# A change to a kernel

A Trainium2 kernel in raw Bass. Each change is traced through the code before it is run; then its result is given, and at the end why.

## The inputs

From the reference program:

~~~python
D_MODEL = 2048
BATCH = 1
SEQ = 256
DEPTH = 2
CHUNK = 64
N_MIXERS = 4
HEAD_DIM = 128
MIX_HEADS = D_MODEL // HEAD_DIM
DIFF_QK_DIM = HEAD_DIM // 2
Q_BLOCK = 128
N_BUCKETS = 32
BUCKET_MAX_DIST = 128
GMLP_WIDTH = D_MODEL
GMLP_BLOCK = 128
GMLP_GROUPS = MIX_HEADS
SWA_WINDOW = 128
SWA_WINDOW_CHUNKS = SWA_WINDOW // CHUNK
SWA_KV_HEADS = MIX_HEADS // 4
SSM_WIDTH = D_MODEL // 2
SSM_GROUP = 16
SSM_GROUPS = SSM_WIDTH // SSM_GROUP
SSM_STATE = 64
MEM_LEN = 256
MEM_HEADS = 4
MEM_WIDTH = MEM_HEADS * HEAD_DIM
FFN_HIDDEN = ((8 * D_MODEL // 3 + 255) // 256) * 256
A_PROJ = 2 * MIX_HEADS * 2 * DIFF_QK_DIM + MIX_HEADS * HEAD_DIM
A_OUT = MIX_HEADS * HEAD_DIM
B_PROJ = 2 * GMLP_WIDTH
B_OUT = GMLP_WIDTH
C_PROJ = (MIX_HEADS + 2 * SWA_KV_HEADS) * HEAD_DIM
C_OUT = MIX_HEADS * HEAD_DIM
D_PROJ = SSM_WIDTH
D_OUT = SSM_WIDTH
EPS = 1e-6
kernel_name = 'hybrid_chunk_causal_trunk'
~~~

The reference program's inputs, by name, type and shape:

~~~text
x: float32 [1, 256, 2048]
mem: float32 [1, 256, 2048]
rel_bias: float32 [32, 16]
norm_mix_g: float32 [2, 2048]
norm_mem_g: float32 [2, 2048]
norm_ffn_g: float32 [2, 2048]
mem_w_kv: float32 [2, 2048, 1024]
mem_q_norm_g: float32 [2, 128]
mem_k_norm_g: float32 [2, 128]
ffn_w_gate: float32 [2, 2048, 5632]
ffn_w_up: float32 [2, 2048, 5632]
ffn_w_down: float32 [2, 5632, 2048]
a_w_in: float32 [1, 2048, 6656]
a_w_out: float32 [1, 2560, 2048]
a_q_norm_g: float32 [1, 64]
a_k_norm_g: float32 [1, 64]
a_lambda_q1: float32 [1, 64]
a_lambda_k1: float32 [1, 64]
a_lambda_q2: float32 [1, 64]
a_lambda_k2: float32 [1, 64]
a_subln_g: float32 [1, 128]
b_w_in: float32 [1, 2048, 4608]
b_w_out: float32 [1, 2560, 2048]
b_ln_g: float32 [1, 2048]
b_ln_b: float32 [1, 2048]
b_w_s: float32 [1, 16, 128, 128]
b_b_s: float32 [1, 16, 128]
c_w_in: float32 [0, 2048, 3584]
c_w_out: float32 [0, 2560, 2048]
c_q_norm_g: float32 [0, 128]
c_k_norm_g: float32 [0, 128]
c_sinks: float32 [0, 16]
d_w_in: float32 [0, 2048, 1536]
d_w_out: float32 [0, 1536, 2048]
d_lambda_re: float32 [0, 64, 64]
d_lambda_im: float32 [0, 64, 64]
d_log_dt: float32 [0, 64]
d_B_re: float32 [0, 64, 64, 16]
d_B_im: float32 [0, 64, 64, 16]
d_C_re: float32 [0, 64, 16, 64]
d_C_im: float32 [0, 64, 16, 64]
d_D: float32 [0, 64, 16]
d_glu_w: float32 [0, 1024, 2048]
d_glu_b: float32 [0, 2048]
~~~

## The kernel

This version passes the check below. Parts that the changes do not touch are left out, as marked.

~~~python
# ... lines 1 to 3 stand in the diff
import concourse.bass as bass
from concourse import mybir
F32 = mybir.dt.float32
F32R = mybir.dt.float32r
ALU = mybir.AluOpType
ACT = mybir.ActivationFunctionType
AX = mybir.AxisListType
P = 128
D = 2048
SEQ = 256
TOK = SEQ // P
MEM = 256
BLOCK = 512
KT = D // P
# ... lines 18 to 21 left out
FFN = 5632
FT = FFN // P
OT = (D + MEM_HEADS * HD) // P
CHUNK_KT = 2
RING = 4
QT = D // BLOCK
HPB = BLOCK // HD
# ... lines 29 to 35 left out
IN_CHUNKS = KT // CHUNK_KT
OUT_CHUNKS = OT // CHUNK_KT
DOWN_CHUNKS = FT // CHUNK_KT
PAIRS = FFN // BLOCK
A_XQ = 3 * QT
B_XQ = 2 * QT
ROW_MEM, ROW_MIX, ROW_FFN = 0, 2 * KT, 4 * KT
# ... lines 43 to 62 left out
AHEAD = 3
HOOK = 4
CROSS_HOOK = 7
class Plan:
    def __init__(self, units, sevens=(), tail=0):
        self.units, self.sevens = units, sevens
        self.seq = [(u, g) for u in range(units - tail) for g in range(2)]
        self.seq += [(u, g) for g in range(2) for u in range(units - tail, units)]
        self.first = tuple(2 * u for u in sevens)
        self.second = tuple(2 * u + 1 for u in sevens)
        self.after = tuple(2 * u + 2 for u in sevens)
GATE_UP, GATE_UP_FIRST = Plan(IN_CHUNKS, (2, 4, 6)), Plan(IN_CHUNKS, (4, 6))
GATE_UP_LATE, GATE_UP_LAST = Plan(IN_CHUNKS, (2, 6)), Plan(IN_CHUNKS)
LATE = (FT - 4 * HPB) // HPB + 1
GATE_UP_PARTS = tuple(u // 2 for u in GATE_UP.sevens)
MIX_PLACE = {2: 2, 4: 0, 6: 1}
MIX_SPLIT = (4, 6, 2)
GATE_HOOK = 3
PAIR_CHUNKS = 2 * IN_CHUNKS
# ... lines 82 to 87 stand in the diff
DOWN_DONE_T = DOWN_DONE + 2
TURN_PAIRS = 2
APPLY = 2
PIECES = KT // CHUNK_KT
WARMING = (5, 5)
CATCH_UP = (6, 7)
CROSS_UNITS = [(2 * pair, t) for t in range(TOK) for pair in range(MEM_HEADS // 2)]
# ... lines 95 to 100 left out
def unit_steps(at, count, every, transpose_at, output_at):
    def unit(offset):
        n = (at - offset) // every
        return n if (at - offset) % every == 0 and 0 <= n < count else None
# ... lines 105 to 119 left out
def bucket_runs():
    b = t5_bucket(np.arange(REL - 1) - (2 * P - 1))
    runs, start = [], 0
    for r in range(1, REL):
        if r == REL - 1 or b[r] != b[start]:
            runs.append((int(b[start]), start, r))
            start = r
    return runs
class Tally:
    def __init__(self, per_turn):
        self.n = {k: 0 for k in per_turn}
        self.per_turn, self.turn = per_turn, None
    def add(self, name, by=1):
        self.n[name] += by
    def at(self, name, more=0):
        n = self.n[name] + more
        if self.turn is None or self.per_turn[name] == 0:
            return n
        return self.turn * self.per_turn[name] + n
    def enter(self, turn):
        self.turn, self.before = turn, dict(self.n)
    def leave(self, turns):
        for k, per in self.per_turn.items():
            assert self.n[k] - self.before[k] in (0, per), (k, self.n[k] - self.before[k])
            if self.n[k] == self.before[k]:
                continue
            self.n[k] += (turns - 1) * per
        self.turn = None
def trunk(nc, x, mem, rel_bias, norm_mix_g, norm_mem_g, norm_ffn_g, mem_w_kv, mem_q_norm_g,
# ... lines 149 to 152 left out
    with ctx:
        sem = lambda name: ctx.enter_context(nc.semaphore(name))
        sb = lambda name, shape, dt=F32: ctx.enter_context(nc.sbuf_tensor(name, shape, dt))
        x_res = sb("x_res", [P, TOK, D])
        raw = sb("raw", [P, RING, CHUNK_KT, BLOCK])
        w_hi = sb("w_hi", [P, RING, CHUNK_KT, BLOCK], F32R)
        w_lo = sb("w_lo", [P, RING, CHUNK_KT, BLOCK], F32R)
# ... lines 160 to 237 left out
        def buffers(pair):
            if pair >= LATE:
                return [gate_up_sums[0]] * len(GATE_UP_LATE.sevens)
            if pair == 0:
                return [gate_up_sums[1], gate_up_sums[0]]
            return [gate_up_sums[(pair + i) % 2] for i in range(len(GATE_UP.sevens))]
        def plan_of(pair):
            return GATE_UP_FIRST if pair == 0 else GATE_UP if pair < LATE else GATE_UP_LATE if pair < PAIRS - 1 else GATE_UP_LAST
# ... lines 246 to 260 left out
        raw_loaded = [sem(f"raw_loaded{s}") for s in range(RING)]
        hi_ready = sem("hi_ready")
        chunk_split = sem("chunk_split")
# ... lines 264 to 281 left out
        sums = sem("sums")
# ... lines 283 to 290 left out
        step = sem("step")
# ... lines 292 to 305 left out
        first_token_done = sem("first_token_done")
        weights_summed = sem("weights_summed")
        sums_hi = sem("sums_hi")
        sums_split = sem("sums_split")
        sums_used = sem("sums_used")
# ... lines 311 to 323 stand in the diff
        def ring_place(tally):
            n = tally.n["chunk"]
            ring_turn = n // RING
            if tally.turn is not None:
                ring_turn = tally.turn * (tally.per_turn["chunk"] // RING) + ring_turn
            return ring_turn, n % RING
# ... lines 330 to 336 left out
        def pair_banks(pair, first, last):
            sets = [(first, first + 1, O_BANKS, O_BANKS + 1), (last, last + 1, T_BANKS, T_BANKS + 1)]
            return sets[pair % 2], sets[1 - pair % 2]
# ... lines 340 to 343 left out
        def columns(j):
            return slice(j * BLOCK, (j + 1) * BLOCK)
        STREAM_GAIN = (ROW_FFN, ROW_MIX + KT, ROW_FFN + KT)
        ROOTS = [(TOK, N_MEM), (TOK * HPB, None), (TOK, N_MIX0), (TOK * HPB, None), (TOK * HPB, None)]
        for group in range(QT):
            if group >= 2:
                ROOTS.append((TOK * HPB, None))
            ROOTS += [(TOK * BLOCK // QK, None)] * 2
        ROOTS += [(TOK * HPB, None)] * 2
        ROOTS += [(TOK, N_FFN0), (TOK, N_MIX1), (TOK * HPB, None), (TOK, N_LN), (TOK, N_FFN1)]
        GIVEN = {norm: q + 1 for q, (_, norm) in enumerate(ROOTS) if norm is not None}
# ... lines 355 to 357 left out
        def layer_steps(layer, b, cross_step, diff_step):
            if b in ((2, 3), (3, 4))[layer]:
                return (lambda c: cross_step(IN_CHUNKS * (b - 2 - layer) + c)) if cross_step else None, CROSS_HOOK
            if layer == 0 and b >= 4:
                group, third = divmod(b - 4, 3)
                return (lambda c: diff_step(group, IN_CHUNKS * third + c)), DIFF_HOOKS[third]
# ... lines 364 to 368 left out
                return [("outputs", (b - 7) // 3)]
            return []
        SPARE_BLOCK = ("stream", 2)
        DOWN_LAST = ("stream", 2 * QT - 1)
        block = ctx.enter_context(nc.Block())
# ... lines 374 to 386 stand in the diff
                for c in chunks:
                    load(ktiles(w), c * CHUNK_KT, b * BLOCK)
            mem_t = mem[0].rearrange("(t p) n -> p t n", p=P)
            def load_memory(i):
                part = slice(i * CHUNK_KT * P, (i + 1) * CHUNK_KT * P)
                sp.dma_start(side[:, :, part], mem_t[:, :, part]).then_inc(mem_loaded[i], 16)
# ... lines 393 to 397 left out
            for row, count, source in ((ROW_MIX, 2 * KT, norm_mix_g.rearrange("l (k p) -> (l k) p", p=P)),
# ... lines 399 to 401 left out
                sp.dma_start(table[row:row + count, :], source).then_inc(table_loaded, 16)
            for i in range(2):
                part = slice(i * QK, (i + 1) * QK)
                sp.dma_start(table[ROW_AQ:ROW_AQ + 1, part], a_q_norm_g).then_inc(table_loaded, 16)
                sp.dma_start(table[ROW_AK:ROW_AK + 1, part], a_k_norm_g).then_inc(table_loaded, 16)
            for layer in range(2):
                for b in range(2):
                    load_block(mem_w_kv[layer], b, range(PIECES - 2 if (layer, b) == (0, 0) else 0, IN_CHUNKS))
            for layer, (w_in, w_out, blocks) in enumerate(((a_w_in, a_w_out, A_BLOCKS), (b_w_in, b_w_out, B_BLOCKS))):
                for _, _, b in blocks:
                    load_block(w_in[0], b, range(IN_CHUNKS))
                if layer == 0:
                    for b, c in TAIL_CHUNKS + END_CHUNKS:
# ... lines 415 to 426 stand in the diff
        @block.tensor
        def _(pe):
            tally = Tally(per_turn(TURN_PAIRS))
# ... lines 430 to 439 stand in the diff
                    pe.wait_ge(T_free, c + 1)
                steps = [(a, t) for a in range(CHUNK_KT) for t in range(TOK)]
                if token_first:
                    steps.sort(key=lambda at: at[1])
                for a, t in steps:
                    k = order[c] * CHUNK_KT + a
                    rows = slice(t * P, (t + 1) * P)
                    o = bank[outs[t]][:, :]
                    nc.tensor.matmul(o, hi[:, k, rows], w_hi[:, slot, a, :], start=(first and a == 0), stop=False)
                    nc.tensor.matmul(o, hi[:, k, rows], w_lo[:, slot, a, :], start=False, stop=False)
                    last = nc.tensor.matmul(o, lo[:, k, rows], w_hi[:, slot, a, :], start=False,
                                            stop=(last_one and a == CHUNK_KT - 1))
                    if token_first and (a, t) == (CHUNK_KT - 1, 0):
                        last.then_inc(first_token_done, 1)
                last.then_inc(chunk_used, 1)
                tally.add("chunk")
            def transpose4(tile, loaded=None):
                if loaded is not None:
# ... lines 458 to 472 left out
            def tile_of(tensor, j):
                return lambda t, a: tensor[:, t, j * BLOCK + a * P:j * BLOCK + (a + 1) * P]
# ... lines 475 to 484 left out
            def after(kind, j):
# ... lines 486 to 494 left out
                elif kind in ("mem_values", "values", "spatial"):
                    tally.add("evac")
                    pe.wait_ge(evacuated, tally.at("evac"))
                    if kind == "spatial" and j < 2:
                        spatial_weights(j)
            def mix(j):
                tally.add("evac")
                pe.wait_ge(evacuated, tally.at("evac"))
# ... lines 503 to 511 left out
            def run_block(previous, side_T, chunks, ready=(), steps=None, hook=HOOK, order=None, piece_ready=(), end=False):
                base = 2 * parity[0]
                parity[0] ^= 1
                for c in range(chunks):
                    if steps is not None:
                        steps(c)
                    for kind, j in previous:
                        if kind == "gated":
                            if c == hook:
                                mix(j)
                            elif c == hook + 2:
                                transpose4(y_tile)
                        elif c == hook:
                            after(kind, j)
                    product(side_T, (base, base + 1), c, order or range(chunks), c == 0, c == chunks - 1, ready,
                            piece_ready, token_first=(end and c == chunks - 1))
            def three(o, hi, lo, weight_hi, weight_lo, first, last_one):
                nc.tensor.matmul(o, hi, weight_hi, start=first, stop=False)
                nc.tensor.matmul(o, hi, weight_lo, start=False, stop=False)
                return nc.tensor.matmul(o, lo, weight_hi, start=False, stop=last_one)
# ... lines 532 to 538 stand in the diff
                      w_lo[:, slot, 1, :], first, last_one).then_inc(chunk_used, 1)
                tally.add("chunk")
# ... lines 541 to 547 stand in the diff
                      ).then_inc(chunk_used, 1)
                tally.add("chunk")
                pe.wait_ge(sums_split, tally.at("seven", 1))
                for i, o, (a_hi, a_lo), start in (
                        (0, sums[1], mixes[0], first), (3, adds[2], (hi[:, k, P:2 * P], lo[:, k, P:2 * P]), False),
                        (1, sums[3], mixes[2], first), (2, sums[2], mixes[1], first)):
                    if i == 1 and first:
                        pe.wait_ge(T_free, tally.at("t"))
                    last = three(bank[o][:, :], a_hi, a_lo, weights[0][:, i, :], weights[1][:, i, :], start, last_one and i < 3)
                last.then_inc(sums_used, 1)
                tally.add("seven")
            def run_pair(pair, plan, side_T, weights, banks, events, fresh=False, end=False):
                adds, sums = pair_banks(pair, *banks)
                wait(pe, y0_copied, tally.at("partial"))
                wait(pe, partial_made, tally.at("partial"))
                t_banks[0] = sums[2]
                for c, (u, g) in enumerate(plan.seq):
                    for event in events.get(c, ()):
                        after(*event)
                    if c in plan.first:
                        i = plan.first.index(c)
# ... lines 569 to 571 left out
                        seven_first(side_T, u, adds, sums, i == 0, i == len(plan.sevens) - 1)
                    elif c in plan.second:
                        i = plan.second.index(c)
                        seven_second(side_T, u, i % 2 if pair >= PAIRS else MIX_PLACE[u], weights[i], adds, sums, i == 0, i == len(plan.sevens) - 1)
                        if i == len(plan.sevens) - 1:
                            tally.add("partial")
                    else:
                        if plan is GATE_UP_FIRST and c == len(plan.seq) - 1:
# ... lines 580 to 586 stand in the diff
                u = FIRST_UNIT[f"cross {layer}"] + n
                wait(pe, T_free, tally.at("t"))
                wait(pe, exp_done, u)
                for i in range(2):
                    last = nc.tensor.matmul(bank[S_BANK][:, i * MEM:(i + 1) * MEM],
# ... lines 592 to 618 left out
            def cross_step(layer, at):
                s, tr, o = cross_steps(at)
                if o is not None:
                    cross_output(layer, o)
                if s is not None:
# ... lines 624 to 719 left out
            for layer, blocks in enumerate((A_BLOCKS, B_BLOCKS)):
# ... lines 721 to 725 left out
                if layer == 0:
# ... lines 727 to 738 left out
                    for i, (b, c) in enumerate(END_CHUNKS):
# ... lines 740 to 743 left out
                        product(mixer_T, (bases[b], bases[b] + 1), c, OUT_ORDER, c == 0, c == OUT_CHUNKS - 1,
# ... lines 745 to 750 left out
                for j in range(first, QT):
                    run_block(previous, mixer_T, OUT_CHUNKS, (0, OUT_EARLY) if j == 0 else (), order=OUT_ORDER)
                    previous = [("stream", j)]
                banks = (2 * parity[0], 2 * (parity[0] ^ 1))
                run_pair(0, plan_of(0), stream_T, buffers(0), banks, {HOOK: previous}, fresh=True)
                hidden = {GATE_HOOK: [("hidden", 0)]}
                with pe.Fori(0, (LATE - 2) // TURN_PAIRS) as turn:
                    tally.enter(turn)
                    for pair in (1, 2):
                        run_pair(pair, plan_of(pair), stream_T, buffers(pair), banks, hidden)
                    tally.leave((LATE - 2) // TURN_PAIRS)
                for pair in range(LATE - 1, PAIRS):
                    run_pair(pair, plan_of(pair), stream_T, buffers(pair), banks, hidden)
                run_pair(PAIRS, DOWN[0], hidden_T, down_sums[0], banks, hidden, fresh=True)
                if layer == 0:
                    events = {HOOK: [("stream", 0)], DOWN_NEXT: [("stream", 1)],
                              DOWN_DONE_T: [("collected", 0), ("stream", 2)]}
                else:
                    events = {DOWN_NEXT: [("final", 1)]}
                run_pair(PAIRS + 1, DOWN[1], hidden_T, down_sums[1], banks, events, fresh=True, end=(layer == 1))
                parity[0] ^= 1
                previous = [("stream", QT - 1)]
# ... lines 773 to 784 stand in the diff
                act.wait_ge(weights_summed, tally.at("seven", 1))
                nc.scalar.activation(weights[0], weights[2][:, :, :], ACT.Copy).then_inc(sums_hi, 1)
                tally.add("seven")
            def high_mix(place, made=1):
                act.wait_ge(mixes_made, tally.at("mix", made))
                tally.add("mix")
                hi, _, whole = mixes_at[place]
                nc.scalar.activation(hi, whole, ACT.Copy).then_inc(mixes_hi, 1)
            parity = [0]
            t_banks = [T_BANKS]
            def block_banks():
                base = 2 * parity[0]
                parity[0] ^= 1
                act.wait_ge(chunk_used, tally.at("chunk", -AHEAD - 1))
                return base
            def scrap_free():
                wait(act, transposed, tally.at("t"))
                wait(act, sums, tally.at("sums"))
            def norm_squares(base, norm):
                scrap_free()
                for t in range(TOK):
                    if norm is None:
                        last = nc.scalar.activation(y[:, t, :], bank[base + t][:, :], ACT.Square)
                    else:
                        last = nc.scalar.activation(y[:, t, :], bank[base + t][:, :], ACT.Square,
                                                    scale=factor(act, norm, t))
                last.then_inc(squares, 1)
            def high_part(dest, gain_row=None):
                act.wait_ge(transposed, tally.at("t", 1))
                for b in range(2):
                    if gain_row is None:
                        last = nc.scalar.activation(dest[:, 2 * b:2 * b + 2, :], half_T(t_banks[0], b), ACT.Copy)
                    else:
                        for a in (2 * b, 2 * b + 1):
                            last = nc.scalar.activation(dest[:, a, :], ktile(t_banks[0], a), ACT.Copy, scale=col(gain_row(a)))
                    last.then_inc(hi_T, 1)
                tally.add("t")
            def heads_T(dest, gain_row):
                act.wait_ge(transposed, tally.at("t", 1))
                for b in range(2):
                    last = nc.scalar.activation(dest[:, 2 * b:2 * b + 2, :], half_T(T_BANKS, b), ACT.Copy,
                                                scale=col(gain_row))
                last.then_inc(T_free, 1)
                tally.add("t")
            def stream_sums(source, j, ready, value):
                act.wait_ge(ready, value)
# ... lines 831 to 834 left out
                last.then_inc(sums, 1)
                tally.add("sums")
            NORM_OF = {"keys": N_MIX0, "queries": N_MIX0, "values": N_MIX0, "mem_keys": N_MEM, "mem_values": N_MEM}
            def stage1(kind, j, untransposed=0):
# ... lines 839 to 843 left out
                elif kind in ("mem_values", "values"):
                    base = block_banks()
                    for t in range(TOK):
                        dest = mem_v[:, j, t, :] if kind == "mem_values" else v_a[:, j % 2, t, :]
                        last = nc.scalar.activation(dest, bank[base + t][:, :], ACT.Copy,
                                                    scale=factor(act, NORM_OF[kind], t))
# ... lines 850 to 862 left out
            def stage2(kind, j, hidden=None):
# ... lines 864 to 885 left out
                elif kind == "spatial" and j < 2:
                    act.wait_ge(transposed, tally.at("t", 1))
                    for b in range(2):
                        first = 2 * HPB * j + HPB * b
                        last = nc.scalar.activation(ws_T[:, first:first + HPB, :],
                                                    bank[T_BANKS + b][:, :].rearrange("p (a q) -> p a q", a=HPB), ACT.Copy)
                    last.then_inc(T_free, 1)
                    tally.add("t")
            def run_block(previous, chunks, hidden=None, steps=None, hook=HOOK, ahead=AHEAD):
                for c in range(chunks):
                    if c < chunks + ahead - AHEAD:
                        splits(1)
# ... lines 898 to 900 left out
                    if steps is not None:
# ... lines 902 to 905 left out
            def take_pair(adds, layer, from_banks=False):
                if from_banks:
                    act.wait_ge(chunk_used, tally.at("chunk", -AHEAD - 1))
                scrap_free()
                for t in range(TOK):
# ... lines 911 to 914 left out
                    last = nc.scalar.activation(y[:, t, :], source, ACT.Silu, scale=factor(act, (N_FFN0, N_FFN1)[layer], t))
                last.then_inc(evacuated, 1)
            def run_pair(pair, plan, weights, banks, events, mixes=None, end=False, early=()):
                _, sums = pair_banks(pair, *banks)
                t_banks[0] = sums[2]
                for c in range(len(plan.seq)):
                    ahead = c + AHEAD
                    if c in early:
                        for event in events.get(c, ()):
                            event()
                    if ahead in plan.second:
# ... lines 926 to 932 stand in the diff
                    if mixes is not None and c in mixes:
                        i = mixes.index(c)
                        if pair < PAIRS:
                            high_mix(MIX_PLACE[MIX_SPLIT[i]], (2, 2, 1)[i])
                        else:
                            high_mix(i % 2)
                    if plan.sevens and c == plan.second[-1]:
                        act.wait_ge(chunk_used, tally.at("chunk", -RING))
                        nc.scalar.activation(partial[:, 0, :], bank[sums[0]][:, :], ACT.Copy).then_inc(y0_copied, 1)
                        tally.add("partial")
                t_banks[0] = T_BANKS
            def copy_T(u, width):
                act.wait_ge(at_done, u + 1)
                wait(act, o_done, u - 1)
                nc.scalar.activation(at_T[:, u % 2, 0:width], bank[AT_BANK][:, 0:width], ACT.Copy).then_inc(at_copied, 1)
            def cross_step(layer, at):
                s, tr, _ = cross_steps(at)
                if s is not None:
# ... lines 951 to 959 left out
                if tr is not None:
                    copy_T(FIRST_UNIT[f"cross {layer}"] + tr, HPB * P)
            def diff_step(group, at, steps_of=diff_steps):
                s, tr, _ = steps_of(at)
                if tr is not None:
                    copy_T(FIRST_UNIT["diff"] + group * GROUP_UNITS + tr, DIFF_WIDTH)
                if s is not None:
# ... lines 967 to 987 left out
            def memory_piece(i):
                act.wait_ge(transposed, tally.at("t", 1))
                for a in range(CHUNK_KT):
                    last = nc.scalar.activation(mem_T[0][0][:, i * CHUNK_KT + a, :], ktile(T_BANKS + i % 2, a), ACT.Copy,
                                                scale=col(ROW_MEM + i * CHUNK_KT + a))
# ... lines 993 to 1066 left out
            for layer, blocks in enumerate((A_BLOCKS, B_BLOCKS)):
# ... lines 1068 to 1093 left out
                run_pair(0, plan_of(0), buffers(0), banks, {0: [lambda: stage1(*previous[0])], HOOK: [lambda: stage2(*previous[0])]},
                         GATE_UP_HIGH)
                def hidden_events(hidden, adds=None):
                    return {0: [lambda: take_pair(adds, layer, adds is not None)],
                            GATE_HOOK: [lambda: stage2("hidden", layer, hidden)]}
                with act.Fori(0, (LATE - 2) // TURN_PAIRS) as turn:
                    tally.enter(turn)
                    for i in range(TURN_PAIRS):
                        first = turn * (TURN_PAIRS * HPB) + i * HPB
                        run_pair(1 + i, plan_of(1 + i), buffers(1 + i), banks, hidden_events(aT_hi[:, bass.ds(first, HPB), :]),
                                 early=(GATE_HOOK,))
                    tally.leave((LATE - 2) // TURN_PAIRS)
                for pair in range(LATE - 1, PAIRS):
                    run_pair(pair, plan_of(pair), buffers(pair), banks, hidden_events(aT_hi[:, (pair - 1) * HPB:pair * HPB, :]),
                             early=(GATE_HOOK,))
                mixes = [tuple(c - MIX_HIGH for c in plan.first) for plan in DOWN]
                run_pair(PAIRS, DOWN[0], down_sums[0], banks,
                         hidden_events(aT_hi[:, FT - HPB:FT, :], pair_banks(PAIRS - 1, *banks)[0]), mixes[0])
# ... lines 1112 to 1117 left out
                run_pair(PAIRS + 1, DOWN[1], down_sums[1], banks, events, mixes[1], end=(layer == 1))
# ... lines 1119 to 1125 left out
        def _(dve):
            tally = Tally(per_turn(TURN_PAIRS))
            def link(ins):
                ins.then_inc(step, 1)
                tally.add("step")
                dve.wait_ge(step, tally.at("step"))
# ... lines 1132 to 1137 stand in the diff
                    tally.add("chunk")
            last_buffer = [None]
            def sum_weights(weights):
                ring_turn, slot = ring_place(tally)
                b11, b21, b12, b22 = range(CHUNK_KT * slot, CHUNK_KT * slot + 4)
                total = weights[2]
                for s in (slot, slot + 1):
                    dve.wait_ge(raw_loaded[s], ring_turn * 16 + 16)
                wait(dve, sums_used, tally.at("seven", 0 if weights is last_buffer[0] else -1))
                last_buffer[0] = weights
                link(nc.vector.tensor_tensor(total[:, 0:2, :], raw_tiles[:, b22:b21:-1, :], raw_tiles[:, b21:b22 + 1:2, :],
                                             ALU.subtract))
                link(nc.vector.tensor_tensor(total[:, 2, :], raw_tiles[:, b12, :], total[:, 0, :], ALU.subtract))
                nc.vector.tensor_tensor(total[:, 3, :], raw_tiles[:, b11, :], total[:, 2, :], ALU.subtract
                                        ).then_inc(weights_summed, 1)
            def low_sums(weights):
                hi, lo, total = weights
                dve.wait_ge(sums_hi, tally.at("seven", 1))
                nc.vector.tensor_tensor(lo, total[:, :, :], hi.bitcast(F32), ALU.subtract).then_inc(sums_split, 1)
                tally.add("seven")
            def mix_hidden(i, u):
                place, part = i % 2, slice(u * CHUNK_KT, (u + 1) * CHUNK_KT)
                mixes = mix_raw[:, place, :, :]
                wait(dve, sums_used, tally.at("seven", -1 if i else 0))
                whole = partial[:, 2 * TOK - 1, :].rearrange("p (a q) -> p a q", a=CHUNK_KT)
                link(nc.vector.tensor_tensor(whole, aT_hi[:, part, :].bitcast(F32), aT_lo[:, part, :].bitcast(F32), ALU.add))
                (a11, a21), (a12, a22) = ((whole[:, a, 0:P], whole[:, a, P:2 * P]) for a in range(CHUNK_KT))
# ... lines 1165 to 1175 left out
            def block_banks(ahead=AHEAD + 1, spare=False):
                dve.wait_ge(chunk_used, tally.at("chunk", -ahead))
# ... lines 1178 to 1189 left out
            def norm_sums(groups):
                tally.add("sq")
                dve.wait_ge(squares, tally.at("sq"))
                wait(dve, pow_given, tally.n["pow"])
# ... lines 1194 to 1228 left out
            def low_part(dest, high, gain_row=None, place=None):
                high = high.bitcast(F32)
                for b in range(2):
                    tally.add("split_t")
                    dve.wait_ge(hi_T, tally.at("split_t"))
# ... lines 1234 to 1245 left out
            def norm_of_stream():
                tally.add("sums", QT)
                dve.wait_ge(sums, tally.at("sums"))
                wait(dve, pow_given, tally.n["pow"])
# ... lines 1250 to 1252 left out
            NORM_OF = {"keys": N_MIX0, "queries": N_MIX0, "mem_keys": N_MEM, "outputs": None}
# ... lines 1254 to 1259 left out
            def stage1a(kind, j, ahead=AHEAD + 1):
# ... lines 1261 to 1272 left out
                elif kind == "stream":
                    if (kind, j) == DOWN_LAST:
                        dve.wait_ge(chunk_used, tally.at("chunk", -AHEAD - 1))
                        outs = down_adds[0][1::2]
                    else:
                        base = block_banks(ahead, (kind, j) == SPARE_BLOCK)
                        outs = (base, base + 1)
                    add_stream(j % QT, outs).then_inc(y_ready, 1)
                elif kind == "spatial":
                    block_banks()
                    tally.add("evac")
                    dve.wait_ge(evacuated, tally.at("evac"))
# ... lines 1285 to 1300 left out
            def gated(j):
                tally.add("evac")
                dve.wait_ge(evacuated, tally.at("evac"))
# ... lines 1304 to 1346 left out
            def times_gate(layer, ups):
                tally.add("evac")
                dve.wait_ge(evacuated, tally.at("evac"))
# ... lines 1350 to 1353 left out
            def take_pair(adds, layer):
                dve.wait_ge(chunk_used, tally.at("chunk", -AHEAD - 1))
# ... lines 1356 to 1363 left out
            def collect(sums, half=None):
                tally.add("partial")
                dve.wait_ge(y0_copied, tally.at("partial"))
                dve.wait_ge(sums_used, tally.at("seven"))
                y1, y2, y3 = (bank[sums[i]][:, :] for i in (1, 2, 3))
# ... lines 1369 to 1372 left out
                if half is not None:
# ... lines 1374 to 1379 left out
            def run_pair(pair, plan, weights, banks, events, mixes=None, half=None, end=False, early=()):
                sums = pair_banks(pair, *banks)[1]
                t_banks[0] = sums[2]
                for c in range(len(plan.seq)):
                    ahead = c + AHEAD
                    if ahead in plan.first:
                        i = plan.first.index(ahead)
                        if i == 0 and 0 < pair < PAIRS:
                            dve.wait_ge(weights_summed, tally.at("seven", 1))
                            last_buffer[0] = weights[i]
                        else:
                            sum_weights(weights[i])
                    if ahead in plan.after:
                        low_sums(weights[plan.after.index(ahead)])
# ... lines 1394 to 1400 stand in the diff
                            event()
                    if half is not None and c + MIX_MAKE in plan.first:
                        i = plan.first.index(c + MIX_MAKE)
                        mix_hidden(i, plan.sevens[i])
                    if mixes is not None and c in mixes:
                        i = mixes.index(c)
                        low_mix(i % 2 if pair >= PAIRS else MIX_PLACE[MIX_SPLIT[i]])
                    if plan.sevens and c == plan.after[-1]:
                        collect(sums, half)
                t_banks[0] = T_BANKS
            def run_block(previous, chunks, hidden=None, steps=None, hook=HOOK, early=None, ahead=AHEAD):
                for c in range(chunks):
                    if early is not None:
                        early(c)
                    if c < chunks + ahead - AHEAD:
                        splits(1)
                    if steps is not None:
                        steps(c)
                    for kind, j in previous:
# ... lines 1420 to 1423 left out
                        if kind == "gated":
                            if c == hook:
                                gated(j)
                            elif c == hook + 2:
                                stage2(kind, j)
                        elif c == hook:
                            stage2(kind, j, hidden)
            def cross_step(layer, at):
                s, _, _ = cross_steps(at)
                if s is not None:
# ... lines 1434 to 1475 left out
            def memory_part(j):
                hi, lo = mem_T[1]
                for b in range(2):
                    tally.add("split_t")
                    dve.wait_ge(hi_T, tally.at("split_t"))
# ... lines 1481 to 1484 left out
            def memory_piece(i):
                tally.add("split_t")
                dve.wait_ge(hi_T, tally.at("split_t"))
# ... lines 1488 to 1536 left out
            pairs = lam_in[:, :, :].rearrange("p (a b) s -> p a b s", b=2)
            link(nc.vector.tensor_tensor(pairs[:, :, 0, :], pairs[:, :, 0, :], pairs[:, :, 1, :], ALU.mult))
            nc.vector.tensor_reduce(lam[:, 0:2], pairs[:, :, 0, :], AX.X, ALU.add).then_inc(lam_sums, 1)
# ... lines 1540 to 1543 left out
            for layer, blocks in enumerate((A_BLOCKS, B_BLOCKS)):
# ... lines 1545 to 1578 left out
                def take_last():
                    adds = pair_banks(PAIRS - 1, *banks)[0]
                    dve.wait_ge(chunk_used, tally.at("chunk", -AHEAD - 1))
                    times_gate(layer, [bank[adds[2 * t + 1]][:, :] for t in range(TOK)])
                with dve.Fori(0, (LATE - 2) // TURN_PAIRS) as turn:
                    tally.enter(turn)
                    for i in range(TURN_PAIRS):
                        first = turn * (TURN_PAIRS * HPB) + i * HPB
                        run_pair(1 + i, plan_of(1 + i), buffers(1 + i), banks, hidden_events(1 + i, bass.ds(first, HPB)),
                                 early=(GATE_HOOK,))
                    tally.leave((LATE - 2) // TURN_PAIRS)
                for pair in range(LATE - 1, PAIRS):
                    run_pair(pair, plan_of(pair), buffers(pair), banks, hidden_events(pair, slice((pair - 1) * HPB, pair * HPB)),
                             early=(GATE_HOOK,))
                mixes = [tuple(c - MIX_LOW for c in plan.first) for plan in DOWN]
                events = hidden_events(PAIRS, slice(FT - HPB, FT))
                events[0] = [take_last]
                run_pair(PAIRS, DOWN[0], down_sums[0], banks, events, mixes[0], half=0)
                first_adds = pair_banks(PAIRS, *banks)[0]
                down_adds[0] = pair_banks(PAIRS + 1, *banks)[0]
                ready = y_ready if layer == 0 else x_final
                def take_first():
                    dve.wait_ge(chunk_used, tally.at("chunk", -AHEAD - 1))
                    for j in range(2):
                        last = add_stream(j, first_adds[j::2])
                    last.then_inc(ready, 2)
                def take_third():
                    dve.wait_ge(chunk_used, tally.at("chunk", -AHEAD - 1))
                    add_stream(2, down_adds[0][0::2]).then_inc(ready, 1)
# ... lines 1608 to 1611 left out
                run_pair(PAIRS + 1, DOWN[1], down_sums[1], banks, events, mixes[1], half=1, end=(layer == 1))
                parity[0] ^= 1
                previous = [DOWN_LAST]
            for t in range(TOK):
                if t == 0:
                    dve.wait_ge(first_token_done, 1)
                else:
                    dve.wait_ge(chunk_used, tally.at("chunk"))
                x = x_res[:, t, columns(QT - 1)]
# ... lines 1621 to 1627 stand in the diff
                pool.wait_ge(pool_step, tally.at("step"))
            def sum_weights(weights, used):
                ring_turn, slot = ring_place(tally)
                b11, b21, b12, b22 = range(CHUNK_KT * slot, CHUNK_KT * slot + 4)
                total = weights[2]
                for s in (slot, slot + 1):
                    pool.wait_ge(raw_loaded[s], ring_turn * 16 + 16)
                wait(pool, sums_used, used)
                link(nc.gpsimd.tensor_tensor(total[:, 0:2, :], raw_tiles[:, b22:b21:-1, :], raw_tiles[:, b21:b22 + 1:2, :],
                                             ALU.subtract))
                link(nc.gpsimd.tensor_tensor(total[:, 2, :], raw_tiles[:, b12, :], total[:, 0, :], ALU.subtract))
                nc.gpsimd.tensor_tensor(total[:, 3, :], raw_tiles[:, b11, :], total[:, 2, :], ALU.subtract
# ... lines 1640 to 1647 stand in the diff
            link(nc.gpsimd.memset(ident[:, :], 0.0))
            nc.gpsimd.affine_select(out=ident[:, :], in_=ident[:, :], compare_op=ALU.not_equal, fill=1.0, base=0,
                                    pattern=[[-1, P]], channel_multiplier=1).then_inc(consts, 1)
            pool.wait_ge(biasT_loaded, 16)
            for bucket, first, end in bucket_runs():
                last = nc.gpsimd.tensor_copy(rel_row[:, REL - 1 - end:REL - 1 - first], biasT[:, bucket:bucket + 1].to_broadcast([HEADS, end - first]))
            last.then_inc(rel_made, 1)
            for q, (count, norm) in enumerate(ROOTS):
                pool.wait_ge(pow_asked, q + 1)
                dest = pow_out[:, q % 2, 0:count] if norm is None else rstd[:, norm, :]
                nc.gpsimd.tensor_tensor(dest, pow_in[:, q % 2, 0:count], halves[:, 0:count], ALU.pow
                                        ).then_inc(pow_given, 1)
                if norm in (N_FFN0, N_FFN1):
                    layer = (N_FFN0, N_FFN1).index(norm)
                    blocks = 4 + sum(len(b) for b in (A_BLOCKS, B_BLOCKS)[:layer + 1])
                    tally.n["chunk"] = (IN_CHUNKS * blocks + QT * OUT_CHUNKS * (layer + 1) + PAIR_CHUNKS
                                        + layer * (PAIRS * PAIR_CHUNKS + QT * DOWN_CHUNKS))
                    per_layer = sum(len(plan_of(p).sevens) for p in range(PAIRS)) + sum(len(p.sevens) for p in DOWN)
                    tally.n["seven"] = layer * per_layer + len(GATE_UP_FIRST.sevens)
                    with pool.Fori(0, (LATE - 2) // TURN_PAIRS) as turn:
                        tally.enter(turn)
# ... lines 1669 to 1675 stand in the diff
        "a_k_norm_g", "a_lambda_q1", "a_lambda_k1", "a_lambda_q2", "a_lambda_k2", "a_subln_g",
        "b_w_in", "b_w_out", "b_ln_g", "b_ln_b", "b_w_s", "b_b_s"]
def kernel(**inputs):
    import numpy as _np
    import concourse.bacc as _bacc
    from concourse import mybir as _mybir
    from concourse.bass_utils import run_bass_kernel_spmd as _run
    nc = _bacc.Bacc("TRN2", target_bir_lowering=False, num_devices=1, dynamic_dma_scratch_size=1024)
    arrays, args = {}, []
    for name in _INS:
        a = _np.ascontiguousarray(inputs[name])
        arrays[f"in_{name}_dram"] = a
        args.append(nc.dram_tensor(f"in_{name}_dram", a.shape, _mybir.dt.from_np(a.dtype), kind="ExternalInput").ap())
    args.append(nc.dram_tensor("out_0_dram", (1, SEQ, D), _mybir.dt.float32, kind="ExternalOutput").ap())
# ... lines 1690 to 1692 left out
~~~

## The check

Each version is built for the chip and then run in the instruction-level simulator with its race detector on. The run must end, and the outputs must be finite and agree with the reference within bounds. A version can fail by a data race, a semaphore race, a deadlock, NaN or inf, wrong values, a read of memory that it has not written, or a refusal by the build. The simulator fills memory that was never written with NaN and refuses most reads of bytes that still belong to an earlier tile.

## Change 1, to the kernel above

~~~diff
--- before.py
+++ after.py
@@ -1,3 +1,4 @@
+import collections
 import math
 from contextlib import ExitStack
 import numpy as np
@@ -82,6 +83,7 @@
 TAIL_UNITS = 4
 DOWN = (Plan(DOWN_CHUNKS, (4, 6, 9, 11, 14, 16, 19)), Plan(DOWN_CHUNKS, (5, 7, 10, 12, 15, 17), TAIL_UNITS))
 MIX_MAKE, MIX_HIGH, MIX_LOW = 6, 5, 4
+ADDED = (3, 6, 7, 10, 11)
 GATE_UP_HIGH, GATE_UP_LOW = (1, 6, 8), (2, 7, 9)
 DOWN_NEXT = 7
 DOWN_DONE = 2 * DOWN_CHUNKS - TAIL_UNITS
@@ -311,13 +313,17 @@
         memory_kept = sem("memory_kept")
         memory_split = sem("memory_split")
         mixes_made = sem("mixes_made")
+        negated = sem("negated")
+        low_added = [sem(f"low_added{s}") for s in range(RING)]
         mixes_hi = sem("mixes_hi")
         mixes_split = sem("mixes_split")
         y0_copied = sem("y0_copied")
         partial_made = sem("partial_made")
         gate_summed = sem("gate_summed")
         def per_turn(pairs):
-            return dict(chunk=PAIR_CHUNKS * pairs, t=pairs, y=pairs, split_t=2 * pairs, evac=pairs, sq=0, sums=0, pow=0,
+            by_slot = {f"added{s}": pairs * sum(c % RING == s for c in ADDED) for s in range(RING)}
+            return dict(by_slot, split=(PAIR_CHUNKS - len(ADDED)) * pairs, negated=len(ADDED) * pairs,
+                        chunk=PAIR_CHUNKS * pairs, t=pairs, y=pairs, split_t=2 * pairs, evac=pairs, sq=0, sums=0, pow=0,
                         step=(2 * len(GATE_UP.sevens) + 1) * pairs, seven=len(GATE_UP.sevens) * pairs, partial=pairs,
                         gate=TOK * pairs, mix=0)
         assert PAIR_CHUNKS % RING == 0
@@ -374,13 +380,19 @@
         @block.sync
         def _(sp):
             tally = Tally(per_turn(1))
-            def load(w, k0, first_col):
+            kinds = collections.deque([False] * RING, RING)
+            def load(w, k0, first_col, added=False):
                 ring_turn, slot = ring_place(tally)
                 if tally.turn is not None or ring_turn > 0:
-                    sp.wait_ge(chunk_split, tally.at("chunk", 1 - RING))
+                    if kinds[0]:
+                        sp.wait_ge(low_added[slot], tally.at(f"added{slot}") * 16)
+                    else:
+                        sp.wait_ge(chunk_split, tally.at("split", -sum(not kind for kind in list(kinds)[1:])))
                 sp.dma_start(raw[:, slot], w[:, k0:k0 + CHUNK_KT, bass.ds(first_col, BLOCK)]
                              ).then_inc(raw_loaded[slot], 16)
                 tally.add("chunk")
+                tally.add(f"added{slot}" if added else "split")
+                kinds.append(added)
             def ktiles(w):
                 return w.rearrange("(k p) n -> p k n", p=P)
             def load_block(w, b, chunks):
@@ -415,12 +427,15 @@
                         load_block(w_out[0], b, [OUT_ORDER[c]])
                 for b in range(3 if layer == 0 else 0, QT):
                     load_block(w_out[0], b, OUT_ORDER)
-                with sp.Fori(0, PAIRS) as pair:
+                for c in range(IN_CHUNKS):
+                    for w in (ffn_w_gate, ffn_w_up):
+                        load(ktiles(w[layer]), c * CHUNK_KT, 0)
+                with sp.Fori(0, PAIRS - 1) as pair:
                     tally.enter(pair)
                     for c in range(IN_CHUNKS):
-                        for w in (ffn_w_gate, ffn_w_up):
-                            load(ktiles(w[layer]), c * CHUNK_KT, pair * BLOCK)
-                    tally.leave(PAIRS)
+                        for g, w in enumerate((ffn_w_gate, ffn_w_up)):
+                            load(ktiles(w[layer]), c * CHUNK_KT, pair * BLOCK + BLOCK, 2 * c + g in ADDED)
+                    tally.leave(PAIRS - 1)
                 for half, plan in enumerate(DOWN):
                     for u, g in plan.seq:
                         load_block(ffn_w_down[layer], 2 * half + g, [u])
@@ -430,10 +445,17 @@
             parity = [0]
             t_banks = [T_BANKS]
             asked = dict(cross_scores=0, diff_scores=0, transposed=0)
-            def product(side_T, outs, c, order, first, last_one, ready=(), piece_ready=(), token_first=False):
+            def weights_ready(slot, added=False):
+                if added:
+                    pe.wait_ge(low_added[slot], tally.at(f"added{slot}", 1) * 16)
+                    tally.add(f"added{slot}")
+                else:
+                    pe.wait_ge(chunk_split, tally.at("split", 1))
+                    tally.add("split")
+            def product(side_T, outs, c, order, first, last_one, ready=(), piece_ready=(), token_first=False, added=False):
                 hi, lo = side_T
                 _, slot = ring_place(tally)
-                pe.wait_ge(chunk_split, tally.at("chunk", 1))
+                weights_ready(slot, added)
                 if c in ready:
                     pe.wait_ge(T_free, tally.at("t"))
                 if c in piece_ready:
@@ -532,7 +554,7 @@
             def seven_first(side_T, u, adds, sums, first, last_one):
                 hi, lo = side_T
                 _, slot = ring_place(tally)
-                pe.wait_ge(chunk_split, tally.at("chunk", 1))
+                weights_ready(slot)
                 k = u * CHUNK_KT
                 three(bank[adds[0]][:, :], hi[:, k, 0:P], lo[:, k, 0:P], w_hi[:, slot, 0, :], w_lo[:, slot, 0, :], False, False)
                 three(bank[sums[0]][:, :], hi[:, k + 1, 0:P], lo[:, k + 1, 0:P], w_hi[:, slot, 1, :],
@@ -541,7 +563,7 @@
             def seven_second(side_T, u, place, weights, adds, sums, first, last_one):
                 hi, lo = side_T
                 _, slot = ring_place(tally)
-                pe.wait_ge(chunk_split, tally.at("chunk", 1))
+                weights_ready(slot)
                 k = u * CHUNK_KT
                 mixes = [(mixes_at[place][0][:, i, :], mixes_at[place][1][:, i, :]) for i in range(4)]
                 three(bank[adds[1]][:, :], *mixes[3], w_hi[:, slot, 0, :], w_lo[:, slot, 0, :], False, False
@@ -580,7 +602,7 @@
                             tally.add("mix")
                             pe.wait_ge(mixes_split, tally.at("mix"))
                         product(side_T, (adds[g], adds[2 + g]), u, range(plan.units), u == 0, u == plan.units - 1,
-                                token_first=(end and c == len(plan.seq) - 1))
+                                token_first=(end and c == len(plan.seq) - 1), added=(0 < pair < PAIRS and c in ADDED))
                 t_banks[0] = T_BANKS
             def cross_scores(layer, n):
                 h0, t = CROSS_UNITS[n]
@@ -773,12 +795,14 @@
         @block.scalar
         def _(act):
             tally = Tally(per_turn(TURN_PAIRS))
-            def splits(count, tiles=CHUNK_KT):
+            def splits(count, tiles=CHUNK_KT, added=False):
                 for _ in range(count):
                     ring_turn, slot = ring_place(tally)
                     act.wait_ge(raw_loaded[slot], ring_turn * 16 + 16)
                     if tally.turn is not None or ring_turn > 0:
                         act.wait_ge(chunk_used, tally.at("chunk", 1 - RING))
+                    if added:
+                        nc.scalar.activation(w_lo[:, slot], raw[:, slot], ACT.Copy, scale=-1.0).then_inc(negated, 1)
                     nc.scalar.activation(w_hi[:, slot, 0:tiles], raw[:, slot, 0:tiles], ACT.Copy).then_inc(hi_ready, 1)
                     tally.add("chunk")
             def high_sums(weights):
@@ -926,7 +950,7 @@
                         splits(1, 1)
                         high_sums(weights[plan.second.index(ahead)])
                     elif not end or ahead < len(plan.seq):
-                        splits(1)
+                        splits(1, added=(0 < pair < PAIRS and ahead in ADDED))
                     if c not in early:
                         for event in events.get(c, ()):
                             event()
@@ -1132,6 +1156,7 @@
             def splits(count, tiles=CHUNK_KT):
                 for _ in range(count):
                     _, slot = ring_place(tally)
+                    tally.add("split")
                     dve.wait_ge(hi_ready, tally.at("chunk", 1))
                     nc.vector.tensor_tensor(w_lo[:, slot, 0:tiles], raw[:, slot, 0:tiles], w_hi[:, slot, 0:tiles].bitcast(F32),
                                             ALU.subtract).then_inc(chunk_split, 1)
@@ -1394,7 +1419,9 @@
                     if c in early:
                         for event in events.get(c, ()):
                             event()
-                    if not end or ahead < len(plan.seq):
+                    if 0 < pair < PAIRS and ahead in ADDED:
+                        tally.add("chunk")
+                    elif not end or ahead < len(plan.seq):
                         splits(1, 1 if ahead in plan.second else CHUNK_KT)
                     if c not in early:
                         for event in events.get(c, ()):
@@ -1621,7 +1648,8 @@
                 nc.vector.tensor_tensor(x, bank[down_adds[0][2 * t + 1]][:, :], x, ALU.add).then_inc(x_final, 1)
         @block.gpsimd
         def _(pool):
-            tally = Tally(dict(step=2 * TURN_PAIRS, chunk=PAIR_CHUNKS * TURN_PAIRS, seven=len(GATE_UP.sevens) * TURN_PAIRS))
+            tally = Tally(dict(step=2 * TURN_PAIRS, chunk=PAIR_CHUNKS * TURN_PAIRS, seven=len(GATE_UP.sevens) * TURN_PAIRS,
+                               negated=len(ADDED) * TURN_PAIRS))
             def link(ins):
                 ins.then_inc(pool_step, 1)
                 tally.add("step")
@@ -1640,8 +1668,16 @@
                                         ).then_inc(weights_summed, 1)
             def sum_pair(pair):
                 start = tally.n["chunk"]
-                tally.n["chunk"] = start + plan_of(pair).first[0]
-                sum_weights(buffers(pair)[0], tally.at("seven", 0 if buffers(pair)[0] is buffers(pair - 1)[-1] else -1))
+                if plan_of(pair).sevens:
+                    tally.n["chunk"] = start + plan_of(pair).first[0]
+                if plan_of(pair).sevens:
+                    sum_weights(buffers(pair)[0], tally.at("seven", 0 if buffers(pair)[0] is buffers(pair - 1)[-1] else -1))
+                for c in ADDED:
+                    slot = c % RING
+                    tally.add("negated")
+                    pool.wait_ge(negated, tally.at("negated"))
+                    nc.gpsimd.dma_start(w_lo[:, slot].bitcast(F32), raw[:, slot], accum_op=ALU.add
+                                        ).then_inc(low_added[slot], 16)
                 tally.n["chunk"] = start + PAIR_CHUNKS
                 tally.add("seven", len(plan_of(pair).sevens))
             nc.gpsimd.memset(halves[:, :], -0.5)
@@ -1669,7 +1705,7 @@
                         for pair in (1, 2):
                             sum_pair(pair)
                         tally.leave((LATE - 2) // TURN_PAIRS)
-                    for pair in range(LATE - 1, PAIRS - 1):
+                    for pair in range(LATE - 1, PAIRS):
                         sum_pair(pair)
 _INS = ["x", "mem", "rel_bias", "norm_mix_g", "norm_mem_g", "norm_ffn_g", "mem_w_kv", "mem_q_norm_g",
         "mem_k_norm_g", "ffn_w_gate", "ffn_w_up", "ffn_w_down", "a_w_in", "a_w_out", "a_q_norm_g",
~~~

### Trace

1. The hunks in order.
- Import of `collections`; constant `ADDED = (3, 6, 7, 10, 11)`.
- New semaphores `negated` and `low_added[0..3]`; `per_turn` gains `added{s}`, `split`, `negated`.
- SP `load`: the raw-slot reuse wait becomes `low_added[slot]` or `chunk_split`, by the kind of the load four back. The pair loop is peeled: pair 0 outside, then `Fori(0, PAIRS - 1)`.
- PE: `weights_ready` replaces the `chunk_split` wait in `product`, `seven_first` and `seven_second`.
- ACT `splits`: for added chunks a first activation writes `w_lo = -raw`, then `w_hi`.
- DVE: `split` tally; added chunks skip the subtract.
- Pool: `sum_pair` issues an accumulating DMA `w_lo += raw` per added chunk; its range is extended to `PAIRS`.

2. Arithmetic meaning. The old low part is `raw - w_hi`, with `w_hi` the F32R-rounded raw. The new code does `nc.scalar.activation(w_lo[:, slot], raw[:, slot], ACT.Copy, scale=-1.0)`, so `w_lo` (F32R) holds -round(raw). The DMA then adds raw: `-w_hi + raw`. This equals the old low part if the rounding is symmetric, and rounding to F32R of -raw is sign-symmetric. The DMA destination is `w_lo[:, slot].bitcast(F32)`, so source and destination are both F32 and no cast occurs. The sum then sits unrounded to F32R in bytes read as F32R. Is the low part exact there? raw has 24 significant bits and w_hi keeps the leading ones, so the difference has few bits and is representable in a reduced mantissa, as the old DVE subtract also relied on. The values agree.

3. Legality of the DMA. The Trainium skill's DMA page says per-element accumulate is SWDGE only (GpSimd); the issuer is `nc.gpsimd`, and the add runs SBUF to SBUF. Shape is [128, 2, 512] on both sides, partitions in dim 0. The destination names each element once. Descriptor scratch: `dynamic_dma_scratch_size=1024` is a builder parameter, unchanged. Does it hold this DMA? Per partition the two 512-element runs are contiguous, 4 KiB: at least 128 pairs, at least 8 read and 8 write per engine plus completion. Whether 1024 bytes suffices is not shown by any printed line, and the Trainium skill does not state the unit's limit; the ring is recycled in any case. This stays an open but unsupported doubt.

4. Order around the DMA. `negated` is incremented by the activation that writes w_lo, at its completion. Pool waits `negated >= tally.at("negated")` after `add`, that is n for the nth. The DMA reads raw, for which ACT had waited `raw_loaded[slot]`; Pool is ordered after ACT's write, hence after the load. Before the ACT write, `act.wait_ge(chunk_used, tally.at("chunk", 1 - RING))` says the chunk four back was consumed by PE, so the old w_lo is free. Is the w_lo slot also being written by DVE for that older chunk? For an unadded older chunk, PE consumed it after `chunk_split`, so that write is done. On the fifth chunk the condition holds: chunk n needs n-3 uses, meaning chunk n-4 was used.

5. The PE wait for an added chunk. It is `low_added[slot] >= 16*(added+1)`. Does this cover w_hi too? ACT issues the `w_lo` activation with `negated`, then the `w_hi` activation with `hi_ready`. The DMA depends on `negated` only, the first of the two. PE then reads `w_hi[:, slot, a, :]` after `low_added` alone. For unadded chunks, `chunk_split` follows DVE's wait on `hi_ready`, which covers w_hi. For added chunks DVE does no work, only `tally.add("chunk")`. So is there any other path from the `w_hi` write to PE?
- ACT continues to later chunks: chunk n+1's `hi_ready` comes after chunk n's, but PE reads chunk n before waiting for chunk n+1's split.
- `high_sums`, `weights_summed`, `sums_hi` concern other chunks.
- `hi_ready` itself is waited on by DVE, for a later chunk, at `tally.at("chunk", 1)`; that feeds the later `chunk_split`, after the product in PE's order.
For c = 3 in pair 1, PE waits `low_added[3] >= 16`, then `nc.tensor.matmul(o, hi[:, k, rows], w_hi[:, slot, a, :], ...)`. Nothing printed orders the `w_hi` activation completion before it, unless a tensor wait elsewhere covers it.

6. Other PE waits to test. Before c = 3 the loop runs `events.get(c)`: with `GATE_HOOK = 3`, `hidden = {GATE_HOOK: [("hidden", 0)]}` triggers `after("hidden", 0)` at c = 3, whose body is partly left out; it presumably waits on gate data. ACT with AHEAD = 3 splits chunk 3 at iteration c = 0, and `take_pair` (event 0) runs after that split, since 0 is not in `early`. Its `evacuated` increment follows the w_hi activation in ACT's program order, so for c = 3 PE may get cover through in-order ACT completion. For c = 6, ACT splits at c = 3; `early=(GATE_HOOK,)` puts event 3 before the split, so no event follows it. For c = 7 the split is at ACT's c = 4, followed by nothing until c = 5.

7. Cover for c = 6, continued. GATE_UP sevens (2, 4, 6) give first = 4, 8, 12 and second = 5, 9, 13. ADDED = 3, 6, 7, 10, 11 are all plain products. Between, PE waits for c = 5 concern chunk 5's split, `sums_split` of seven 0, made from ACT's `high_sums` at ahead = 5 (ACT c = 2), and `T_free` of the hidden event, early at ACT c = 3, all before chunk 6. So chunk 6's w_hi has no event behind it that PE has seen. MIX waits: `mixes_split` comes from DVE's `low_mix` behind `high_mix`, in ACT at `GATE_UP_HIGH` places 1, 6, 8, and the plain branch waits only for `GATE_UP_FIRST`'s last; `mixes` is not passed for pairs 1 to 10. The suspected gap is therefore real for c = 6: the `w_hi` activation and PE's matmul are unordered.

8. The same gap on raw. The second activation also reads `raw[:, slot]`. SP's reload of slot 2 for chunk 10 sees `kinds[0]` true and waits only `low_added[2]`. The old wait, `chunk_split`, followed `hi_ready`. So SP's DMA may overwrite raw with the `w_hi` activation's read of chunk 6 not ordered before it. This is a second instance of the same omission.

9. Counts. SP chunk 7: `added3` is 1, wait 16. Chunk 11: `added3` is 2, wait 32. Chunk 15: `added3` is 3, wait 48; slot 3 has c = 3, 7, 11, so three per pair. Slot 2 has c = 6 and 10, two per pair. The next pair adds those through `turn * per_turn`. For unadded predecessors the wait is the split tally minus the unadded among the last three: at chunk 8 (predecessor 4, last three 5, 6, 7) splits so far in the pair are 0, 1, 2, 4, 5 = 5, minus 1 = 4, which is chunk 4's. At loop entry all kinds are false, and chunks 12 to 15 are unadded too, so the traced body is right for each trip. PE's `split` is 11 per pair, equal to DVE's increments. `low_added` has one DMA in flight per slot, since the next write to the slot follows PE's use.

10. Deadlock. `LATE` is (44 - 16)//4 + 1 = 8; Pool's loop covers pairs 1 to 6, then 7 to 10, matching `0 < pair < PAIRS` with PAIRS = 11. Pool's `sum_weights` waits for raw chunks 4 and 5, whose loads need only the splits of chunks 0 and 1, so chunk 3's DMA behind it is not starved. Pair 10 has no sevens and goes straight to the DMAs. No cycle appears.

11. Weighing. Counts, operands and values hold up. The fault is that `low_added` orders the low part alone: for c = 6 neither PE's read of `w_hi` nor SP's overwrite of `raw` is ordered after the second activation. The DMA's roughly 2 µs fixed cost would likely hide it in time, so values would probably stay right, but a race detector judges by ordering. The forecast is a data race on `w_hi` or `raw`, with a pass as the remaining possibility if a left-out wait covers it.

Verdict before the run: it fails with a data race (chance of passing: 19 in 100).

### Result

The version failed with a data race.

~~~text
RaceCondition: Single-core race (core 0)
WRITE(raw) without proper synchronization with prior op READ(raw) which is Activation instruction #490, but this WRITE is only synchronized with Activation instructions through #489. The current op is SDMA packets on HWDGE queue of SP (qSPDynamicHW) engines 0,1,2,3,4,5,6,7,8,9,10,11,12,13,14,15 (#217 on engine 0).
Prior Instruction I-12819 : ACT Activation out=[dt.float32r@w_hi_set+3072:[[4096, 128], [1, 1024]]] in=[dt.float32@raw_set+3072:[[4096, 128], [1, 1024]], 0, 1, 0] func=ActivationFunctionType.Copy  update:S[hi_ready]++1
Current Instruction I-510 :  SP DMACopy wait:S[low_added3]>=R[SP_tmp_507] out=[dt.float32@raw_set+3072:[[4096, 128], [512, 2], [1, 512]], R64[SP_bcreg0_lo:SP_bcreg0_hi]] in=[dt.float32@in_ffn_w_up_dram_set:R[SP_tmp_500][[5632, 128], [720896, 2], [1, 512]], R64[SP_bcreg0_lo:SP_bcreg0_hi]] queue=qSPDynamicHW mode=Copy oob_is_err=True cce_op=AluOpType.bypass single_packet=False ant_dge_precooked=True  update:S[raw_loaded3]+=16
~~~

## Trying a fix

Step 8 found this omission, which step 5 gives for `w_hi`. The message shows it in slot 3 (offset 3072): SP's I-510 waits `low_added3`, covering Activation #489 but not #490, the `hi_ready` copy. `negated` must follow both reads; swapping them cures SP and PE together.

~~~diff
--- before.py
+++ after.py
@@ -802,7 +802,7 @@
                     if tally.turn is not None or ring_turn > 0:
                         act.wait_ge(chunk_used, tally.at("chunk", 1 - RING))
+                    nc.scalar.activation(w_hi[:, slot, 0:tiles], raw[:, slot, 0:tiles], ACT.Copy).then_inc(hi_ready, 1)
                     if added:
                         nc.scalar.activation(w_lo[:, slot], raw[:, slot], ACT.Copy, scale=-1.0).then_inc(negated, 1)
-                    nc.scalar.activation(w_hi[:, slot, 0:tiles], raw[:, slot, 0:tiles], ACT.Copy).then_inc(hi_ready, 1)
                     tally.add("chunk")
             def high_sums(weights):
~~~

`negated` now belongs to the later of the two in-order activations, so Pool's DMA and its `low_added` carry both to PE and SP. Counts, values and waits are unchanged, and the swap adds no cycle. The remaining risk is a fault hidden behind the first: the accumulating DMA's descriptor space, or a left-out line that leaned on the old `chunk_split` order. The counts recounted hold, so a pass is likely. Chance of passing: 83 in 100.

The patched version passed the check.

The pass confirms that one hunk of two swapped activations removes the reported race and hides no second fault from this check; it was not run on a chip. The patch cures the fault and gives up the overlap of Pool's DMA with the `w_hi` copy. "`negated` must follow both reads" is too strong: waits on `hi_ready` in SP's `load` and PE's `weights_ready` would also order both accesses.

## Why change 1 failed

A semaphore wait orders only what its increment follows: here `low_added` stands behind the negation, not behind the later copy that reads the same `raw` slot. The rule comes from the message and the code; the Trainium skill's overview agrees that engines are ordered only by semaphores. Before the change DVE's `dve.wait_ge(hi_ready, ...)` ahead of each `chunk_split` protected both accesses, SP's refill of `raw` and PE's read of `w_hi`.

On a chip the DMA's roughly 2 µs fixed cost likely outlasts the copy (about 1 µs by the ScalarE page's formula), but nothing guarantees it; not run.

The trace in hindsight. Steps 5 and 8 decided it, and both hold; step 8 named SP's overwrite of `raw`, the reported access, using slot 2 where the message has slot 3. Recounted and sound: 11 `split` per pair, three added chunks in slot 3 and two in slot 2, waits 16, 32 and 48, `LATE` 8, the four splits awaited at chunk 8.

Step 6 guessed at the left-out body of `after` ("presumably", "may"); the finding did not need it. The PE read of `w_hi`, the trace's other instance, was not reported; the patched version orders it too. Its pass also settles, for the build and the simulator, the scratch-size doubt of step 3, the values of step 2 and the rolled Pool loop that step 10 traced.

To carry over. When a chunk's completion signal is moved to another path, list every instruction that reads or writes the chunk's buffers, and check for every consumer, including the load that refills the source, that what it waits for follows each instruction it depends on.
